# A change to a kernel

A Trainium2 kernel in raw Bass. Each change is traced through the code before it is run; then its result is given, and at the end why.

## The inputs

From the reference program:

~~~python
D_MODEL = 1024
BATCH = 1
SEQ = 1024
DEPTH = 2
CHUNK = 64
N_META = 16
HEAD_DIM = 64
N_GROUPS = 4
GROUP_W = D_MODEL // N_GROUPS
MIX_W = N_GROUPS * GROUP_W
CONV_K = 3
SWA_HEADS = GROUP_W // HEAD_DIM
SWA_KV_HEADS = SWA_HEADS // 2
SWA_GQA = SWA_HEADS // SWA_KV_HEADS
SWA_WINDOW = 128
SWA_WIN_CHUNKS = SWA_WINDOW // CHUNK
ROPE_THETA = 500000.0
ROPE_DIMS = HEAD_DIM // 4
RET_HEADS = GROUP_W // HEAD_DIM
RET_THETA = 10000.0
RET_EPS = 1e-6
RWKV_HEADS = GROUP_W // HEAD_DIM
DECAY_LORA = 32
A_LORA = 32
V_LORA = 32
G_LORA = 64
RWKV_GN_EPS = 64e-5
D_FF = 256 * round(8 * D_MODEL / 3 / 256)
LN_EPS = 1e-5
ALPHA = (2 * DEPTH) ** 0.25
BETA = (8 * DEPTH) ** -0.25
CONV_P = 3 * GROUP_W
SWA_P = SWA_HEADS * HEAD_DIM + 2 * SWA_KV_HEADS * HEAD_DIM
RET_P = 4 * GROUP_W
RWKV_SIZES = (GROUP_W, GROUP_W, GROUP_W, DECAY_LORA, A_LORA, G_LORA)
RWKV_P = sum(RWKV_SIZES)
IN_SIZES = (CONV_P, SWA_P, RET_P, RWKV_P)
IN_P = sum(IN_SIZES)
~~~

The reference program's inputs, by name, type and shape:

~~~text
x: float32 [1, 1024, 1024]
meta_tokens: float32 [16, 1024]
ln_in_g: float32 [1024]
ln_in_b: float32 [1024]
w_in: float32 [2, 1024, 3200]
conv_w: float32 [2, 3, 256]
swa_sinks: float32 [2, 4]
rwkv_mu: float32 [2, 896]
rwkv_w0: float32 [2, 256]
rwkv_w_up: float32 [2, 32, 256]
rwkv_a0: float32 [2, 256]
rwkv_a_up: float32 [2, 32, 256]
rwkv_g_up: float32 [2, 64, 256]
rwkv_k_k: float32 [2, 256]
rwkv_k_a: float32 [2, 256]
rwkv_r_k: float32 [2, 4, 64]
rwkv_gn_w: float32 [2, 256]
rwkv_gn_b: float32 [2, 256]
rwkv_v0: float32 [1, 256]
rwkv_v_down: float32 [1, 256, 32]
rwkv_v_up: float32 [1, 32, 256]
w_out: float32 [2, 1024, 1024]
ln1_g: float32 [2, 1024]
ln1_b: float32 [2, 1024]
ffn_w_up: float32 [2, 1024, 5632]
ffn_conv_w: float32 [2, 3, 5632]
ffn_w_down: float32 [2, 2816, 1024]
ln2_g: float32 [2, 1024]
ln2_b: float32 [2, 1024]
~~~

## The kernel

This version passes the check below. Parts that the changes do not touch are left out, as marked.

~~~python
from contextlib import ExitStack
import concourse.bass as bass
import numpy as np
from concourse import mybir
F32 = mybir.dt.float32
ALU = mybir.AluOpType
ACT = mybir.ActivationFunctionType
AX = mybir.AxisListType
DEPTH, D, META, SEQ = 2, 1024, 16, 1024
TOK = META + SEQ
P = 128
KD = D // P
D_FF = 2816
KF = D_FF // P
NUP = 2 * KF
HD = 64
ALPHA = (2 * DEPTH) ** 0.25
LN_EPS, RET_EPS, GN_EPS = 1e-5, 1e-6, 64e-5
# ... lines 19 to 22 left out
NCH = len(CHUNKS)
CW = CHUNKS[0][1]
NU = DEPTH * NCH
# ... lines 26 to 29 left out
def chunk_of(u):
    return CHUNKS[u % NCH]
# ... lines 32 to 48 left out
IN_TILES = ["lo", "r0", "r1", "k0", "k1", "v0", "v1", "cc0", "cx0", "cb0", "cc1", "cx1", "cb1",
            "rq0", "rq1", "rk0", "rk1", "rv0", "rv1", "rg0", "rg1", "sq0", "sq1", "sk", "sv"]
# ... lines 51 to 53 left out
RET_PART = ["rq0", "rq1", "rk0", "rk1", "rv0", "rv1", "rg0", "rg1"]
CONV_PART = ["cc0", "cx0", "cb0", "cc1", "cx1", "cb1"]
SWA_PART = ["sq0", "sq1", "sk", "sv"]
def input_part(u):
    if u == 0:
        return MIX_PART + RET_PART + SWA_PART + CONV_PART
    return MIX_PART + ([] if u == 1 else RET_PART) + CONV_PART + SWA_PART
def in_order(u):
# ... lines 62 to 71 stand in the diff
    return "lv1" if layer_of(u) else "ss1"
def small_by_vector(name):
    return name[0] == "b"
SMALL_AT, SMALL_FREED, SMALL_PREV = {}, {}, {}
_n = [0, 0]
for _u in range(NU):
    _last = {}
    for _name in small_order(_u):
        _n[small_by_vector(_name)] += 1
        SMALL_AT[_u, _name] = len(SMALL_AT)
        SMALL_FREED[_u, _name] = _n[small_by_vector(_name)]
# ... lines 83 to 85 left out
def all_blocks():
    out = [(0, name) for name in in_order(0)] + [(1, name) for name in RET_PART]
    for u in range(NU - 1):
        for m in range(KD):
            out.append((u, f"out{m}"))
            if u and m == 0:
                out.append((u - 1, "mean2"))
            if u and m == 4:
                out.append((u - 1, "var2"))
        out += [(u if name in ("mean1", "var1") else u + 1, name) for name in in_order(u + 1)]
        out += [(u, f"up{f}") for f in range(NUP)]
        if u == NU - 2:
            out += [(u + 1, f"out{m}") for m in range(KD)]
        for m in range(KD):
            out.append((u, f"dn{m}"))
            if u == NU - 2 and m in (0, 3):
                out.append((u + 1, "var1" if m else "mean1"))
    for f in range(NUP):
        out.append((NU - 1, f"up{f}"))
        if f in (0, LAST_VAR):
            out.append((NU - 2, "var2" if f else "mean2"))
    return out + [(NU - 1, f"dn{m}") for m in range(KD)]
def nth_norm(i):
    return {2 * NU - 3: 2 * NU - 2, 2 * NU - 2: 2 * NU - 3}.get(i, i)
LAST_VAR = 12
DOWN_ENDS = {(KF * m + KF - 1) // KD: m for m in range(KD)}
BLOCKS = all_blocks()
# ... lines 113 to 119 stand in the diff
    _n[by_vector(_name)] += 1
    FREED.append(_n[by_vector(_name)])
def all_uses():
    out = []
    for u, name in BLOCKS:
        l = layer_of(u)
        if name in IN_TILES:
            out.append((l, IN_TILES.index(name), u, name, None))
        elif name[:3] == "out":
            out.append((l, N_IN + int(name[3:]), u, name, None))
        elif name[:2] == "up":
            out.append((l, N_IN + KD + int(name[2:]), u, name, None))
        elif name == "dn0":
            out += [(l, N_IN + KD + NUP + q, u, f"dn{(8 * q + 7) // KF}", q) for q in range(KF)]
    return out
USES = all_uses()
LEVELS = 5
def levels_of(j):
    return 3 if j == 0 else LEVELS
def groups_of(u):
    tiles = tiles_of(u)
    return [tiles[:1], tiles[1:]] if u % NCH == 0 else [tiles]
def nth_group(u, i):
# ... lines 143 to 149 stand in the diff
    C_AT[_c] = sum(C_SIZES[m] for m in C_AT)
NC_COLS = sum(C_SIZES.values())
P_SIZES = dict(mu=7, w0=2, a0=2, v0=2, k_k=2, k_a=2, r_k=2, gn_w=2, gn_b=2, conv=6, ffn=3 * NUP, sink=4,
               up=256, vdown=64, vup=256, ln1=2 * KD, ln2=2 * KD)
P_AT = {}
for _c, _s in P_SIZES.items():
    P_AT[_c] = sum(P_SIZES[m] for m in P_AT)
NP_COLS = sum(P_SIZES.values())
ROW = {name: i for i, name in enumerate(
    ["lo", "r0", "r1", "k0", "k1", "v0", "v1", "q0", "q1", "b0", "b1", "lg0", "lg1", "bo0", "bo1", "pr0", "pr1",
     "rq0", "rq1", "rk0", "rk1", "rv0", "rv1", "rg0", "rg1", "qd0", "qd1", "sq0", "sq1"])}
# ... lines 161 to 167 stand in the diff
    for _ in main:
        for side in sides:
            next(side, None)
def together(main, *sides):
    alongside(main, *sides)
    rest(*sides)
def rest(*sides):
    live = list(sides)
    while live:
        live = [side for side in live if next(side, "ended") != "ended"]
# ... lines 178 to 190 left out
def build(nc, x, meta, weights, params, ln_in, ln_rows, consts, tables, out):
    with ExitStack() as ctx:
        def sb(name, cols):
            return ctx.enter_context(nc.sbuf_tensor(name, [P, cols], F32))
# ... lines 195 to 197 left out
        rows = sb("rows", NROW * (CW + 2))[:, :].rearrange("p (r t) -> p r t", r=NROW)
# ... lines 199 to 204 left out
        gT = sb("gT", KF * CW)[:, :].rearrange("p (k t) -> p k t", k=KF)
        raw = sb("raw", 4 * (CW + 2))[:, :].rearrange("p (r t) -> p r t", r=4)
# ... lines 207 to 218 left out
        tab = sb("tab", 4 * CW)[:, :].rearrange("p (k t) -> p k t", k=4)
# ... lines 220 to 240 left out
        def c(name, n=None):
            a = C_AT[name]
            return con[:, a:a + (n or C_SIZES[name])]
# ... lines 244 to 249 left out
        def row(name, n, a=0):
            return rows[:, ROW[name], 2 + a:2 + a + n]
        def row2(name, n, a=0):
            return rows[:, ROW[name + "0"]:ROW[name + "0"] + 2, 2 + a:2 + a + n]
        def temp(name, n):
            return gT[:, TEMP[name], 0:n]
        def temp2(name, n):
            return gT[:, TEMP[name + "0"]:TEMP[name + "0"] + 2, 0:n]
        ident = c("ident")
        eps_ln, eps_ret, eps_gn = (con[:, C_AT["eps"] + i:C_AT["eps"] + i + 1] for i in range(3))
        psum = ctx.enter_context(nc.psum_tensor("psum", [P, 8, 512], F32))
        def bank(b):
            return psum[:, b, :]
# ... lines 263 to 271 left out
        sd_end, rstd_end, warm = small_cols(2), small_cols(2), small_cols(1)
        mx, nm, rsum, es, den, rden, sk4 = (small_cols(4) for _ in range(7))
        def sem(name):
# ... lines 275 to 281 stand in the diff
            "w_y", "w_yc", "w_cent", "w_sq", "w_ssq", "w_sd", "w_norm", "w_yT", "w_yTc", "w_mix",
            "r_tr", "r_kc", "r_vc", "r_sc", "r_sm", "r_state", "r_o", "r_oc", "r_ssq", "r_sd", "r_mix",
            "a_kept", "a_window", "a_vt", "a_vtc", "a_sc", "a_scm", "a_max", "a_exp", "a_es", "a_pn", "a_pt", "a_ptc",
# ... lines 285 to 294 left out
            return hT[:, :, TILES[j][0]:TILES[j][0] + P]
        def load_input(j, eng):
            src = x[0, P * (j - 1):P * j, :] if j else meta
# ... lines 298 to 303 stand in the diff
            return [(cc, min(n, HD), slice(HD * cc, HD * cc + min(n, HD))) for cc in range(max(n // HD, 1))]
        def znew_before(nth):
            return sum(1 if i % NT == 0 else 2 for i in range(nth))
        def end_bank(i, m):
            return bank(R0 + 2 * i + m // 4)[:, (m % 4) * P:(m % 4 + 1) * P]
        def last_tiles():
            return [(u, j, off) for u in range(NU - NCH, NU) for j, off, n in tiles_of(u) if j]
        @block.sync
        def _(sp):
            first = C_AT["first_end"]
# ... lines 314 to 317 left out
            for i, (l, which, u, name, q) in enumerate(USES):
                if i >= SLOTS:
                    _, _, u0, name0, q0 = USES[i - SLOTS]
                    if q0 is None or q0 in (10, 21):
                        sp.wait_ge(S["blk"], AT[u0, name0] + 1)
# ... lines 323 to 329 left out
                if name == ("rg1" if u == 1 else "lo"):
                    t0, n = chunk_of(u)
                    if u:
                        sp.wait_ge(S["a_rope"], 3 * u)
                        sp.wait_ge(S["r_rope"], 4 * u)
                    sp.dma_start(tab[:, :, 0:n], tables[:, :, t0:t0 + n]).then_inc(S["tab_loaded"], 16)
                if 5 < i < 5 + NT - 2:
                    load_input(i - 3, sp)
                if name == "up0" and u == NU - 1:
                    sp.wait_ge(S["blk"], AT[NU - 1, "out7"] + 1)
# ... lines 340 to 343 left out
        def _(g):
            g.memset(last7[:, :, :], 0.0).then_inc(S["init"], 1)
            g.memset(YW[:, :], 0.0).then_inc(S["init"], 1)
            g.memset(kbuf[:, :, :], 0.0).then_inc(S["init"], 1)
# ... lines 348 to 355 stand in the diff
                    TTg = TT.rearrange("p i h m s -> p (i h) m s")[:n, :m, :, :w]
                    unit = c("i64")[:n, None, :w].broadcast_to([n, m, w])
                    g.wait_ge(S["w_mask1"], g_ + 1)
                    g.tensor_tensor(S1g, S1g, unit, ALU.add).then_inc(S["w_unit"], 1)
# ... lines 360 to 363 left out
                    g.tensor_tensor(TTg[:, :, 0], TTg[:, :, 0], unit, ALU.add).then_inc(S["w_pool"], 1)
            def store(u):
                for i, (uu, j, off) in enumerate(last_tiles()):
                    if uu == u:
                        if u == NU - 1:
                            g.wait_ge(S["end_tile"], j - NT + 3)
                        else:
# ... lines 371 to 379 stand in the diff
            store(NU - 1)
            for b in range(2):
                g.wait_ge(s_out[b], 16 * (len(last_tiles()) // 2))
        @block.scalar
        def _(a):
            act = a.activation
            def evac(u, name, dst, func=ACT.Copy, bias=None, parts=P):
                i, n = AT[u, name], width(u, name)
                a.wait_ge(S["blk"], i + 1)
                kw = {} if bias is None else dict(bias=bias[:parts])
                act(dst[:parts], psum[:parts, i % 2, :n], func, **kw).then_inc(S["evA"], 1)
# ... lines 391 to 412 left out
            def ln_affine(i):
# ... lines 414 to 416 left out
                for m in range(KD):
                    a.wait_ge(S["ln_norm"], KD * nth_norm(i) + m + 1)
                    act(hT[:, m, t0:t0 + n], hT[:, m, t0:t0 + n], ACT.Identity, bias=gb[:, KD + m:KD + m + 1],
                        scale=gb[:, m:m + 1]).then_inc(S["ln_hT"], 1)
            def small(u, name, dst, func=ACT.Copy, bias=None, parts=P):
# ... lines 422 to 424 left out
                act(dst[:parts], psum[:parts, SMALL_BANK[name], :n], func, **kw).then_inc(S["smallA"], 1)
            def project(u):
                n, l = chunk_of(u)[1], layer_of(u)
                squares = ln_squares(2 * (u - 1)) if u else iter(())
                def feature(name):
                    i = AT[u, name]
                    a.wait_ge(S["blk"], i + 1)
                    act(last7[:, u % 2, MIXED.index(name):MIXED.index(name) + 1], psum[:, i % 2, n - 1:n], ACT.Copy)
                    act(row(name, n), psum[:, i % 2, :n], ACT.Copy).then_inc(S["evA"], 1)
# ... lines 434 to 439 left out
                for i, name in enumerate(input_part(u)):
                    if u == 0 and i >= RWKV_START:
                        yield
                    if i == 2:
                        a.wait_ge(S["mixed"], 7 * u + 1)
                        act(row("lo", n)[0:32], row("lo", n)[0:32], ACT.Tanh).then_inc(S["lo_act"], 1)
                        act(row("lo", n)[64:128], row("lo", n)[64:128], ACT.Sigmoid).then_inc(S["lo_act"], 1)
                    if u and i == 10:
                        evac(u - 1, "var1", rstdT[:, :span_of(u - 1, 0)[1]], ACT.Sqrt, eps_ln)
                    if name in MIX_PART:
# ... lines 450 to 460 stand in the diff
                            small(u, f"lw{ct}", temp(f"s{ct}", n), ACT.Sigmoid, pc(u, "w0", ct))
                            small(u, f"la{ct}", temp(f"la{ct}", n), ACT.Sigmoid, pc(u, "a0", ct))
                            small(u, f"lg{ct}", row(f"lg{ct}", n))
                    if i in (4, 5):
                        a.wait_ge(S["kx"], 2 * u + i - 3)
                        act(temp(f"m6{i - 4}", n), row(f"q{i - 4}", n), ACT.Square).then_inc(S["ksq"], 1)
                    if i == 6:
                        small(u, "ss0", temp("m70", n), ACT.Sqrt)
                        small(u, "ss1", temp("m71", n), ACT.Sqrt)
                    advance(squares, 2 if 2 <= i < 6 else 8 if i == 6 else 0)
                    if l and i == 7:
                        small(u, "lt", temp("lt", n), parts=32)
                    if l and i == 8:
                        for ct in range(2):
                            small(u, f"lv{ct}", temp(f"lv{ct}", n), ACT.Sigmoid, pc(u, "v0", ct))
                    if i == 9:
                        a.wait_ge(S["cum"], 2 * u + 2)
                        act(temp2("m7", n), temp2("m6", n), ACT.Exp, scale=-DECAY_SCALE).then_inc(S["dexp"], 1)
                        act(temp2("s", n), temp2("m6", n), ACT.Exp, scale=DECAY_SCALE).then_inc(S["dexp"], 1)
# ... lines 480 to 483 left out
            def values(u):
                n = chunk_of(u)[1]
                i, first = AT[u, "sv"], n - 2 * P
                a.wait_ge(S["a_kept"], u + 1)
                a.wait_ge(S["blk"], i + 1)
# ... lines 489 to 508 stand in the diff
                act(y[:, :, 0], even[:n, 0:128].rearrange("p (t k) -> p t k", t=2), ACT.Copy)
                return act(y[:, :, 1], odd[:n, 0:128].rearrange("p (t k) -> p t k", t=2), ACT.Copy)
            def rwkv(u):
                for gi, group in enumerate(groups_of(u)):
                    g_, ng, n, j0 = nth_group(u, gi), len(group), group[0][2], group[0][0]
# ... lines 514 to 516 left out
                    act(BK[:n, :ng], psum[:n, R0:R0 + 2 * ng:2, :].rearrange("p i (t m k) -> p i t m k", t=2, m=2),
                        ACT.Copy).then_inc(S["w_trc"], 1)
                    for i in range(ng):
                        act(Vt[i][:n], bank(R1 + 2 * i)[:n, 0:256], ACT.Copy)
                    act(X[:n, :ng, :, 0:HD], psum[:n, R1:R1 + 2 * ng:2, 256:512].rearrange("p i (h k) -> p i h k", h=4),
                        ACT.Copy).then_inc(S["w_trc"], 1)
# ... lines 523 to 526 left out
                    for l in range(levels_of(j0)):
# ... lines 528 to 530 left out
                        act(TT.rearrange("p i h m s -> p (i h) m s")[:n, :4 * ng, m0:, :w],
                            psum[:n, R0 + m0:R0 + 2, 0:256 * ng].rearrange("p m (h s) -> p h m s", s=HD)[:, :, :, :w],
                            ACT.Copy).then_inc(S["w_ttc"], 1)
                        if l == 0:
                            a.wait_ge(S["w_lkv"], g_ + 1)
                            act(Xg[:, :, HD:], bank(R3)[:n, 0:256 * ng].rearrange("p (h k) -> p h k", k=HD),
                                ACT.Copy).then_inc(S["w_lkvc"], 1)
                        yield
                    a.wait_ge(S["w_au"], g_ + 1)
                    act(Xg, psum[:n, R2:R2 + ng, :].rearrange("p i (h k) -> p (i h) k", h=4), ACT.Copy).then_inc(S["w_auc"], 1)
                    yield
                    for j, off, n in group:
# ... lines 543 to 547 left out
                        act(Fs[:, :nch], psum[:, R0:R0 + nch, 128:256].rearrange("p c (t k) -> p c t k", t=2),
                            ACT.Copy).then_inc(S["w_fc"], 1)
# ... lines 550 to 561 left out
                act(ws2[:, :4 * nt], ws1[:, :4 * nt], ACT.Sqrt, bias=eps_gn, scale=1.0 / HD).then_inc(S["w_sd"], 1)
                yield
                yield
                for i, (j, off, n) in enumerate(tiles_of(u)):
                    a.wait_ge(S["w_yT"], nth_tile(u, j) + 1)
                    act(mixT[:, 6:8, off:off + n], bank(R0 + i)[:, 0:256].rearrange("p (t s) -> p t s", t=2)[:, :, :n],
                        ACT.Copy).then_inc(S["w_yTc"], 1)
                yield
                yield
            def side(u):
                tiles = tiles_of(u)
                before, n = tiles_before(u), chunk_of(u)[1]
                for i, (j, off, n_) in enumerate(tiles):
                    nth = before + i
                    a.wait_ge(S["r_kc"], nth + 1)
                    act(rVt[:n_], bank(BX)[:n_, 256:512], ACT.Copy).then_inc(S["r_vc"], 1)
# ... lines 578 to 582 left out
                    act(mixT[:, 4:6, off:off + n_], o, ACT.Copy).then_inc(S["r_oc"], 1)
                    yield
                a.wait_ge(S["r_ssq"], u + 1)
                act(rsd[:, :, :n], psum[:, BX:BX + 2, :n], ACT.Sqrt, bias=eps_ret, scale=1.0 / HD).then_inc(S["r_sd"], 1)
# ... lines 587 to 592 left out
                act(Vw[:WIN - P, :, 1], vt[:WIN - P, :, 1], ACT.Copy).then_inc(S["a_vtc"], 1)
                yield
                for i, (j, off, n_) in enumerate(tiles):
# ... lines 596 to 605 left out
                    for m in range(2 if j else 1):
                        rows_m = min(w - P * m, P)
                        ins = act(PT[:rows_m, m, :, :n_], bank(BX + m).rearrange("p (h s) -> p h s", h=4)[:rows_m, :, :n_],
                                  ACT.Copy)
# ... lines 610 to 612 left out
                    act(mixT[:, 2:4, off:off + n_], bank(BX)[:, 0:2 * n_].rearrange("p (g s) -> p g s", g=2),
                        ACT.Copy).then_inc(S["a_mix"], 1)
                    yield
            def finish_tiles(u):
                for i, (uu, j, off) in enumerate(last_tiles()):
                    if uu == u:
                        a.wait_ge(S["end_T"], 2 * i + 1)
                        if i >= 2:
                            a.wait_ge(s_out[i % 2], 16 * (i // 2))
                        act(obuf[:, i % 2, 0:512], bank(BX), ACT.Copy).then_inc(S["end_a"], 1)
                        yield
# ... lines 624 to 629 stand in the diff
                for f in range(NUP):
                    i, buf = AT[u, f"up{f}"], raw[:, f % 4, :]
                    if NUP * u + f >= 4:
                        a.wait_ge(S["fconv"], NUP * u + f - 3)
                    act(buf[:, 0:2], last2[:, (u - 1) % 2, f, :] if u % NCH else c("zero"), ACT.Copy)
                    a.wait_ge(S["blk"], i + 1)
                    act(last2[:, u % 2, f, :], psum[:, i % 2, n - 2:n], ACT.Copy)
                    act(buf[:, 2:2 + n], psum[:, i % 2, :n], ACT.Copy).then_inc(S["evA"], 1)
# ... lines 638 to 641 left out
            def last_norms(u):
# ... lines 643 to 646 left out
                evac(u, "var2", rstdT[:, :span_of(u, 1)[1]], ACT.Sqrt, eps_ln)
# ... lines 648 to 682 left out
        def _(pe):
# ... lines 684 to 690 left out
            def bank_free(i):
                if i >= 2:
                    pe.wait_ge(freed_sem(i - 2), FREED[i - 2])
            def transpose(dst, src, n):
                return pe.transpose(dst, src, ident[:n, :n])
            def feature(u, name, pairs, steps_after=()):
                i, n = AT[u, name], width(u, name)
                bank_free(i)
                for k, (lhsT, rhs) in enumerate(pairs):
                    ins = mm(psum[:, i % 2, :n], lhsT, rhs, start=k == 0, stop=k == len(pairs) - 1)
                    if k in steps_after:
                        yield
                ins.then_inc(S["blk"], 1)
# ... lines 704 to 706 left out
            def small(u, name, pairs, parts=P):
                prev, b, n = SMALL_PREV[u, name], SMALL_BANK[name], chunk_of(u)[1]
                if prev:
                    pe.wait_ge(S["smallV" if small_by_vector(prev) else "smallA"], SMALL_FREED[u, prev])
# ... lines 711 to 724 left out
            def input_tile(j):
# ... lines 726 to 732 left out
                if j in (3, 4):
                    pe.wait_ge(S["smallA"], SMALL_FREED[0, last_small(0)])
                elif j >= 5:
# ... lines 736 to 741 left out
            def project(u):
                n, h, l = chunk_of(u)[1], h_of(u), layer_of(u)
# ... lines 744 to 752 left out
                    pe.wait_ge(S["ln_hT"], KD * (2 * (u - NCH) + 2))
                for i, name in enumerate(input_part(u)):
                    if u and i == 2:
# ... lines 756 to 764 stand in the diff
                        for ct in range(2):
                            for tag, base, rank in (("lw", 0, 32), ("la", 32, 32), ("lg", 64, 64)):
                                small(u, f"{tag}{ct}",
                                      [(up[base:base + rank, ct * P:(ct + 1) * P], row("lo", n)[base:base + rank])])
                    if i == 6:
                        pe.wait_ge(S["ksq"], 2 * u + 2)
                        for ct in range(2):
                            small(u, f"ss{ct}", [(c("ones"), temp(f"m6{ct}", n))])
                    if l and i == 7:
                        pe.wait_ge(S["mixed"], 7 * u + 7)
                        small(u, "lt", [(vdown[:, 32 * ct:32 * ct + 32], row(f"v{ct}", n)) for ct in range(2)], parts=32)
                    if l and i == 8:
                        pe.wait_ge(S["smallA"], SMALL_FREED[u, "lt"])
                        for ct in range(2):
                            small(u, f"lv{ct}", [(vup[0:32, ct * P:(ct + 1) * P], temp("lt", n)[0:32])])
                    if i == 10:
# ... lines 781 to 790 stand in the diff
                pe.wait_ge(S["in_hT"], tiles_of(u)[-1][0] + 1)
                for name in RET_PART:
                    yield from dense(u, name, h_of(u), (3,))
# ... lines 794 to 854 left out
            def rwkv(u):
                first = 1 + ROW["lo"]
                pe.wait_ge(S["smallV"], SMALL_FREED[u, "bo1"])
                for gi, group in enumerate(groups_of(u)):
# ... lines 859 to 865 left out
                    if ng == 2:
                        pe.wait_ge(S["smallA"], SMALL_FREED[u, last_small(u)])
# ... lines 868 to 876 left out
                    def scores(tag, b, col, off):
                        for ct in range(2):
                            for hh in range(2):
                                for cc, w, cs in chunks_in(n):
                                    a0, pb = 2 + off + HD * cc, HD * hh
                                    dst = bank(b + hh)[:, col:col + 256].rearrange("p (t m s) -> p t m s", t=2, m=2)
# ... lines 883 to 906 left out
                    if gi == 0:
                        pe.wait_ge(S["smallA"], SMALL_FREED[u, last_small(u)])
# ... lines 909 to 972 left out
            def side(u):
# ... lines 974 to 983 left out
                pe.wait_ge(S["r_rope"], 4 * u + 4)
                pe.wait_ge(S["r_qd"], 2 * u + 2)
                pe.wait_ge(S["evA"], FREED[AT[u, "rv1"]])
                pe.wait_ge(S["smallA"], SMALL_FREED[u, last_small(u)])
# ... lines 988 to 1037 left out
                pe.wait_ge(S["a_rope"], 3 * u + 3)
# ... lines 1039 to 1065 left out
            def finish_tiles(u):
                for i, (uu, j, off) in enumerate(last_tiles()):
                    if uu == u:
                        pe.wait_ge(S["ln_hT"], KD * (nth_norm(2 * u + 1) + 1))
                        pe.wait_ge(S["a_mix"], tiles_before(min(u + 2, NU - 1)) + len(tiles_of(min(u + 2, NU - 1))))
# ... lines 1071 to 1080 left out
            def mixer_out(u):
# ... lines 1082 to 1084 left out
                pe.wait_ge(S["conv"], 2 * u + 2)
# ... lines 1086 to 1101 left out
            def down(u):
                n = span_of(u, 1)[1]
                first = span_of(u, 0)[1] - n
                for q in range(KF):
                    w = next_slot()
                    for e in range(KD):
# ... lines 1108 to 1111 left out
                        if m == 0:
                            pe.wait_ge(S["glu"], KF * u + k + 1)
                        ins = mm(psum[:, i % 2, :n], w[:, e * P:(e + 1) * P], gT[:, k, first:first + n], start=k == 0, stop=k == KF - 1)
                        if k == KF - 1:
                            ins.then_inc(S["blk"], 1)
# ... lines 1117 to 1127 left out
            def to_tokens(u, m):
                pe.wait_ge(S["evV"], FREED[AT[u, f"dn{m}"]])
# ... lines 1130 to 1165 left out
        def _(v):
            tt, ts, stt = v.tensor_tensor, v.tensor_scalar, v.scalar_tensor_tensor
            done = [0]
            def step(ins):
                ins.then_inc(S["vec"], 1)
                done[0] += 1
                return done[0]
            def after(k):
                v.wait_ge(S["vec"], k)
            def read_out(u, name):
                v.wait_ge(S["evA"], FREED[AT[u, name]])
# ... lines 1177 to 1201 left out
            def residual(u, m, ph):
# ... lines 1203 to 1205 left out
                v.wait_ge(S["blk"], i + 1)
                stt(x, x, ALPHA, psum[:, i % 2, :n], ALU.mult, ALU.add).then_inc(S["evV"], 1)
                if m == 0 or (u, ph) == (NU - 1, 1):
                    return
                v.wait_ge(S["evV"], FREED[i])
                if m > 1:
                    v.wait_ge(S["dm_sum"], 7 * inst + m - 1)
                tt(xs, hT[:, 0, t0:t0 + n] if m == 1 else xs, x, ALU.add).then_inc(S["dm_sum"], 1)
            def ln_center(i):
# ... lines 1215 to 1218 left out
                v.wait_ge(S["blk"], b + 1)
                v.tensor_copy(meanT[:, :n], psum[:, b % 2, :n]).then_inc(S["evV"], 1)
                v.wait_ge(S["evV"], FREED[b])
                for m in range(KD + 2):
# ... lines 1223 to 1225 left out
                    if m >= 3:
# ... lines 1227 to 1230 left out
                        tt(sqsum[:, :n], sqb[:, 0, :n] if q == 1 else sqsum[:, :n], sqb[:, q % 3, :n],
                           ALU.add).then_inc(S["ln_sqs"], 1)
# ... lines 1233 to 1244 left out
            def project(u):
# ... lines 1246 to 1250 left out
                if c0:
                    v.memset(rows[:, 0:7, 1], 0.0).then_inc(S["halo7"], 1)
                else:
                    v.tensor_copy(rows[:, 0:7, 1], last7[:, (u - 1) % 2, :]).then_inc(S["halo7"], 1)
                v.wait_ge(S["halo7"], u + 1)
                def mix(name):
# ... lines 1257 to 1263 left out
                    stt(row(name, n), d, pc(u, "mu", mu_at[name]), row(name, n), ALU.mult, ALU.add).then_inc(S["mixed"], 1)
                    return 7 * u + i + 1
                def key_scale(ct, k):
                    v.wait_ge(S["mixed"], k)
                    ts(row(f"q{ct}", n), row(f"k{ct}", n), pc(u, "k_k", ct), None, ALU.mult).then_inc(S["kx"], 1)
                def short_conv(ct):
# ... lines 1270 to 1285 left out
                    tt(y, y, temp(f"cb{ct}", n), ALU.mult).then_inc(S["conv"], 1)
# ... lines 1287 to 1289 left out
                def chain_a():
                    v.wait_ge(S["smallA"], SMALL_FREED[u, "ss1"])
# ... lines 1292 to 1304 left out
                    for ct in range(2):
                        k = step(stt(b_[ct], q_[ct], -1.0, a_[ct], ALU.mult, ALU.mult))
                        v.tensor_tensor_scan(m6[ct], reset, s_[ct], 0.0, ALU.mult, ALU.add).then_inc(S["cum"], 1)
# ... lines 1308 to 1310 left out
                def values_mix():
                    if l:
                        v.wait_ge(S["smallA"], SMALL_FREED[u, "lv1"])
# ... lines 1314 to 1321 left out
                        for ct in range(2):
                            k = step(tt(val[ct], val[ct], d[ct], ALU.add))
                    else:
                        k = step(v.tensor_copy(vfirst[:, :, t0:t0 + n], row2("v", n)))
                    after(k)
                def chain_b():
# ... lines 1328 to 1340 left out
                        qv = q_[ct][:, first:].rearrange("p (c s) -> p c s", s=HD)
                        mv = m7[ct][:, first:].rearrange("p (c s) -> p c s", s=HD)
                        k = step(tt(qv[:, :, 1:], qv[:, :, 1:], mv[:, :, :HD - 1], ALU.mult))
# ... lines 1344 to 1355 stand in the diff
                    if i == 2:
                        advance(center, 1)
                    if name in MIX_PART:
# ... lines 1359 to 1362 left out
                    if i == 7:
                        chain_a()
                    if i == 9:
# ... lines 1366 to 1372 stand in the diff
                    if name in ("cb0", "cb1"):
                        short_conv(int(name[2]))
                    if name == "sq0":
# ... lines 1376 to 1384 stand in the diff
                        if c0:
                            k = step(v.tensor_copy(kbuf[:, :, 0:META], temp("sk", n)[:, None, 0:META].broadcast_to([P, 2, META])))
                        after(k)
                        v.tensor_copy(kbuf[:, 1, META:KPAD], kbuf[:, 0, WIN - HD:])
                        v.tensor_copy(vbuf[:, 1, META:KPAD], vbuf[:, 0, WIN - HD:]).then_inc(S["a_window"], 1)
                    yield
                yield
# ... lines 1392 to 1416 stand in the diff
                            step(tt(row(f"qd{i}", META), row(name, META), qd[:, i, 0:META], ALU.mult))
                        tt(row(f"qd{i}", n - first, first).rearrange("p (c s) -> p c s", s=P),
                           row(name, n - first, first).rearrange("p (c s) -> p c s", s=P),
                           qd[:, i, None, :].broadcast_to([P, 2, P]), ALU.mult).then_inc(S["r_qd"], 1)
            def project_retention(u):
                for _ in RET_PART:
                    yield
                    yield
            def tile_out(u, j, off, n):
# ... lines 1426 to 1436 left out
                k = step(tt(GT, psum[:, R0:R0 + 2, 0:128].rearrange("p c (t k) -> p c t k", t=2),
                            c("i64")[:, None, None, :].broadcast_to([P, 2, 2, HD]), ALU.add))
                ev = ET.rearrange("p t (c s) -> p t c s", c=2)
                tt(ET.rearrange("p t (c s) -> p c t s", c=2),
                   psum[:, R0:R0 + 2, 256:384].rearrange("p c (t s) -> p c t s", t=2),
                   row2("r", n, off).rearrange("p t (c s) -> p c t s", c=2), ALU.add).then_inc(S["w_gt1"], 1)
# ... lines 1443 to 1452 left out
                for cc in range(2):
                    v.wait_ge(S["w_z"], layer_of(u) * 2 * (NT - 1) + ci + cc)
                    tt(Zb[:, (ci + cc + 1) % 2], bank(R0)[:, 0:128].rearrange("p (t k) -> p t k", t=2), Fs[:, cc],
                       ALU.add).then_inc(S["w_znew"], 1)
                    yield
                yield
            def rwkv(u):
# ... lines 1460 to 1509 left out
                tt(Y3, Y3, wide(ws3), ALU.add).then_inc(S["w_cent"], 1)
                yield
                v.wait_ge(S["w_sq"], u + 1)
                v.tensor_reduce(ws1[:, :4 * nt], ysq[:, :256 * nt].rearrange("p (g k) -> p g k", k=HD),
                                AX.X, ALU.add).then_inc(S["w_ssq"], 1)
# ... lines 1515 to 1523 left out
                for ct in range(2):
# ... lines 1525 to 1527 left out
                    stt(m, m, pc(u, "gn_b", ct), row(f"lg{ct}", n), ALU.add, ALU.mult).then_inc(S["w_mix"], 1)
                yield
            def side(u):
# ... lines 1531 to 1569 left out
                for i, (j, off, n_) in enumerate(tiles):
# ... lines 1571 to 1586 left out
                    tt(sk4[:n_], sink[:n_], nm[:n_], ALU.add).then_inc(S["a_max"], 1)
# ... lines 1588 to 1625 left out
            def up(u):
                n = span_of(u, 0)[1]
                def glu(m):
                    v.wait_ge(S["g_silu"], KF * u + m + 1)
                    tt(gT[:, m, :n], gT[:, m, :n], tmpG[:, m % 2, :n], ALU.mult).then_inc(S["glu"], 1)
                for f in range(NUP):
                    m, s = divmod(f, 2)
                    src, w = raw[:, f % 4, :], layer_of(u) * NP_COLS + P_AT["ffn"] + 3 * f
                    y = tmpG[:, m % 2, :n] if s else gT[:, m, :n]
                    v.wait_ge(S["evA"], FREED[AT[u, f"up{f}"]])
# ... lines 1636 to 1639 left out
                    stt(y, src[:, 0:n], par[:, w:w + 1], y, ALU.mult, ALU.add).then_inc(S["fconv"], 1)
# ... lines 1641 to 1671 left out
            def norm_by_tokens():
# ... lines 1673 to 1677 left out
                for i in range(2):
# ... lines 1679 to 1687 left out
                    stt(obuf[:, i, :], obuf[:, i, :], rstd_end[:, i:i + 1], mix_flat[:, D:2 * D],
                        ALU.mult, ALU.add).then_inc(S["end_tile"], 1)
# ... lines 1690 to 1696 left out
            rest(w_next, s_next)
            for u in range(NU - 1):
# ... lines 1699 to 1701 left out
                rest(project(u + 1))
                sides = [rwkv(u + 1), chain(side(u + 1), *later_inputs(u, input_tile), finish_tiles(u - 1))]
                if u < NU - 2:
                    together(chain(up(u), down(u)), *sides)
                else:
                    together(up(u), *sides)
                    mixer_out(u + 1)
                    rest(down(u))
            together(chain(up(NU - 1), down(NU - 1)), last_norms(NU - 2))
            norm_by_tokens()
def constants():
    con = np.zeros((P, NC_COLS), np.float64)
    def put(name, a):
        a = np.asarray(a, np.float64).reshape(a.shape[0], -1)
        con[:a.shape[0], C_AT[name]:C_AT[name] + a.shape[1]] = a
    i = np.arange(P)
# ... lines 1718 to 1729 stand in the diff
    lv = []
    for l in range(LEVELS):
        b = 2 << l
        lv.append(((t6 // (2 * b) == s6 // (2 * b)) & (t6 % (2 * b) >= b) & (s6 % (2 * b) < b)) + e6)
    put("lvl", np.stack(lv, 1))
    pair = t6 // 2 == s6 // 2
    put("m2", (pair & (t6 > s6)) * 1.0)
    put("m2T", (pair & (t6 < s6)) + e6)
    put("i64", np.eye(HD)[i % HD])
    reset = np.ones((P, CW))
    reset[:, 0] = 0
    reset[:, META::HD] = 0
    put("reset", reset)
    put("mean", np.full((P, P), 1.0 / D))
    gam = np.array([1 - 2.0 ** (-5 - h) for h in range(4)])
    put("dmask", np.stack([np.where(s >= t, gam[h] ** (s - t).clip(0), 0) * HD ** -0.5 for h in range(4)], 1))
    gp = np.stack([gam[2 * ct + i // HD] for ct in range(2)], 1)
    put("qdec", gp[:, :, None] ** (i[None, None, :] + 1))
    gf = np.repeat(gam, HD)[None, :]
    put("kdec", gf ** (P - 1 - i[:, None]) * HD ** -0.5)
    put("kdecM", gf ** (META - 1 - np.arange(META)[:, None]) * HD ** -0.5)
    put("glen", gp ** P)
    u = np.arange(192)[None, :]
    band = np.where(np.where(t < 64, u < 128, u >= 64), 0.0, NEG)
    put("swmask", np.concatenate([np.zeros((P, META)), band], 1))
    put("swmask1", np.concatenate([np.zeros((P, META)), np.full((P, HD), NEG), band[:, HD:]], 1))
    put("eps", np.tile([LN_EPS, RET_EPS, GN_EPS], (P, 1)))
    pos = np.arange(TOK, dtype=np.float32)
    def rope(dim, theta):
        inv = (1.0 / (np.float32(theta) ** (np.arange(0, dim, 2, dtype=np.float32) / np.float32(dim)))).astype(np.float32)
        ang = (pos[None, :] * inv[:, None]).astype(np.float32).astype(np.float64)
        return np.cos(ang), np.sin(ang)
# ... lines 1762 to 1772 stand in the diff
    w_in = a["w_in"]
    off = {"cb": 0, "cc": 256, "cx": 512, "sq": 768, "sk": 1024, "sv": 1152, "rq": 1280, "rk": 1536, "rv": 1792,
           "rg": 2048, "r": 2304, "k": 2560, "v": 2816, "lo": 3072}
    w = np.empty((DEPTH, UNIQUE, P, 1024), np.float32)
    for n, name in enumerate(IN_TILES):
# ... lines 1778 to 1784 stand in the diff
    for g in range(2):
        chan[G + g * P:G + (g + 1) * P] = G + (2 * (np.arange(P) // HD) + g) * HD + np.arange(P) % HD
    w[:, N_IN:N_IN + KD] = a["w_out"][:, chan].reshape(DEPTH, KD, P, KD, P).transpose(0, 3, 2, 1, 4).reshape(DEPTH, KD, P, 1024)
# ... lines 1788 to 1791 left out
    p = np.zeros((DEPTH, P, NP_COLS), np.float32)
    def put(name, v):
        p[:, :v.shape[1], P_AT[name]:P_AT[name] + v.shape[2]] = v
    def cols(v):
        return v.reshape(DEPTH, -1, P).transpose(0, 2, 1)
    put("mu", cols(a["rwkv_mu"]))
    for name, key in (("w0", "rwkv_w0"), ("a0", "rwkv_a0"), ("k_k", "rwkv_k_k"), ("k_a", "rwkv_k_a"),
                      ("r_k", "rwkv_r_k"), ("gn_w", "rwkv_gn_w"), ("gn_b", "rwkv_gn_b")):
        put(name, cols(a[key]))
    last = [max(l - 1, 0) for l in range(DEPTH)]
    put("v0", cols(a["rwkv_v0"][last]))
    put("conv", a["conv_w"].reshape(DEPTH, 3, 2, P).transpose(0, 3, 2, 1).reshape(DEPTH, P, 6))
    put("ffn", a["ffn_conv_w"].reshape(DEPTH, 3, 2, KF, P).transpose(0, 4, 3, 2, 1)
# ... lines 1805 to 1814 left out
    return dict(x=a["x"], meta=a["meta_tokens"], weights=w, params=p, ln_in=ln_in, ln_rows=ln_rows, consts=con, tables=tables)
# ... lines 1816 to 1825 left out
~~~

## The check

Each version is built for the chip and then run in the instruction-level simulator with its race detector on. The run must end, and the outputs must be finite and agree with the reference within bounds. A version can fail by a data race, a semaphore race, a deadlock, NaN or inf, wrong values, a read of memory that it has not written, or a refusal by the build. The simulator fills memory that was never written with NaN and refuses most reads of bytes that still belong to an earlier tile.

## Change 1, to the kernel above

~~~diff
--- before.py
+++ after.py
@@ -62,10 +62,9 @@
     out = []
     for i, name in enumerate(input_part(u)):
         out += (["mean1"] if u and i == 2 else []) + (["var1"] if u and i == 10 else [])
-        out += ["tq0", "sv", "tq1", "tk"] if name == "sv" else [name]
+        out.append(name)
     return out
 SMALL_BANK = dict(lw0=2, la0=3, lg0=4, lw1=5, la1=6, lg1=7, ss0=2, ss1=3, lt=4, lv0=5, lv1=6, bo0=2, bo1=3)
-ROTATED = ("rq0", "rq1", "rk0", "rk1")
 def small_order(u):
     return [name for name in SMALL_BANK if layer_of(u) or name not in ("lt", "lv0", "lv1")]
 def last_small(u):
@@ -113,7 +112,7 @@
 AT = {key: i for i, key in enumerate(BLOCKS)}
 assert len(AT) == len(BLOCKS)
 def by_vector(name):
-    return name[:3] in ("out", "mea") or name[:2] in ("dn", "tq", "tk")
+    return name[:3] in ("out", "mea") or name[:2] == "dn"
 FREED = []
 _n = [0, 0]
 for _u, _name in BLOCKS:
@@ -143,7 +142,7 @@
     return layer_of(u) * (NCH + 1) + (u % NCH + 1 if u % NCH else i)
 def levels_before(group):
     return sum(levels_of(0 if g % (NCH + 1) == 0 else 1) for g in range(group))
-C_SIZES = dict(ident=128, eps=3, zero=2, first_end=0, ones=128, permS=128, maskML=2 * HD, lvl=LEVELS * HD,
+C_SIZES = dict(ident=128, eps=3, zero=2, first_end=0, ones=128, maskML=2 * HD, lvl=LEVELS * HD,
                m2=HD, m2T=HD, i64=HD, reset=CW, mean=128, dmask=512, qdec=256, kdec=256, kdecM=256, glen=4, swmask=208, swmask1=208)
 C_AT = {}
 for _c, _s in C_SIZES.items():
@@ -161,7 +160,7 @@
 NROW = len(ROW)
 MIXED = ["lo", "r0", "r1", "k0", "k1", "v0", "v1"]
 TEMP = dict(d0=0, d1=1, p0=2, p1=3, sk=4, cc1=5, cx1=6, cb1=7, cc0=8, cx0=9, cb0=10, lv0=11, lv1=12, lt=13,
-            rot0=5, rot1=6, rot2=7, rot3=8, m70=14, m71=15, m60=16, m61=17, s0=18, s1=19, la0=20, la1=21)
+            m70=14, m71=15, m60=16, m61=17, s0=18, s1=19, la0=20, la1=21, tq0=18, tq1=19, tk=20)
 KPAD = META + HD
 WIN = KPAD + P
 def alongside(main, *sides):
@@ -275,7 +274,7 @@
             return ctx.enter_context(nc.semaphore(name))
         S = {name: sem(name) for name in (
             "blk", "evA", "evV", "small", "smallA", "smallV", "down_k", "mixed", "halo7", "lo_act", "kx", "ksq", "rkp", "cum", "dexp",
-            "conv", "vec", "r_rope", "r_qd", "a_rope", "fconv", "g_silu", "glu",
+            "conv", "vec", "r_turn", "a_turn", "k_turn", "r_rope", "r_qd", "a_rope", "fconv", "g_silu", "glu",
             "dm_sum", "ln_cent", "ln_sq", "ln_sqs", "ln_rstd", "ln_norm", "ln_hT",
             "w_tr", "w_trc", "w_s1", "w_s2", "w_mask1", "w_mask2", "w_t0", "w_unit", "w_pool", "w_y1", "w_y1m", "w_tt",
             "w_ttc", "w_lkv", "w_lkvc", "w_au", "w_auc", "w_get", "w_gt1", "w_gts", "w_ets", "w_fc", "w_z", "w_znew",
@@ -298,6 +297,8 @@
             eng.dma_start(input_rows(j), src.rearrange("s (k d) -> s k d", k=KD)).then_inc(s_x[j], 16)
         def later_inputs(u, input_tile):
             return [input_tile(j) for j, _, _ in tiles_of(u + 2)] if u + 2 < NCH else []
+        def turned(a, b):
+            return [(a[32 * g:32 * g + 32], b[32 * (g ^ 1):32 * (g ^ 1) + 32]) for g in range(4)]
         def freed_sem(i):
             return S["evV" if by_vector(BLOCKS[i][1]) else "evA"]
         def chunks_in(n):
@@ -348,8 +349,25 @@
             g.memset(vbuf[:, :, :], 0.0).then_inc(S["init"], 1)
             g.memset(PCp, 1.0).then_inc(S["init"], 1)
             g.wait_ge(S["in_con"], 16)
+            def turn_retention(u):
+                n, r = chunk_of(u)[1], ROW["rq0"]
+                g.wait_ge(S["r_rope"], 4 * u)
+                g.wait_ge(S["evA"], FREED[AT[u, "rk1"]])
+                for dst, src in turned(raw[:, 0:4, 0:n], rows[:, r:r + 4, 2:2 + n]):
+                    g.dma_start(dst, src).then_inc(S["r_turn"], 16)
+            def turn_attention(u):
+                n, r, t = chunk_of(u)[1], ROW["sq0"], TEMP["tq0"]
+                g.wait_ge(S["smallV"], SMALL_FREED[u, "bo1"])
+                g.wait_ge(S["evA"], FREED[AT[u, "sq1"]])
+                for dst, src in turned(gT[:, t:t + 2, 0:n], rows[:, r:r + 2, 2:2 + n]):
+                    g.dma_start(dst, src).then_inc(S["a_turn"], 16)
+                g.wait_ge(S["evA"], FREED[AT[u, "sk"]])
+                for dst, src in turned(temp("tk", n), temp("sk", n)):
+                    g.dma_start(dst, src).then_inc(S["k_turn"], 16)
             def rwkv(u):
                 for gi, group in enumerate(groups_of(u)):
+                    if u == 0 and gi == 1:
+                        turn_attention(0)
                     g_, m, n = nth_group(u, gi), 4 * len(group), group[0][2]
                     w, last = min(n, HD), nth_tile(u, group[-1][0])
                     S1g = S1.rearrange("p i h m s -> p (i h) m s")[:n, :m, 1, :w]
@@ -371,9 +389,12 @@
                             g.wait_ge(S["end_a"], i + 1)
                             g.wait_ge(S["end_v"], i + 1)
                         g.dma_start(out[0, P * (j - 1):P * j, :], obuf[:, i % 2, :]).then_inc(s_out[i % 2], 16)
+            turn_retention(0)
             rwkv(0)
             for u in range(NU):
                 if u + 1 < NU:
+                    turn_retention(u + 1)
+                    turn_attention(u + 1)
                     rwkv(u + 1)
                 if u - 1 >= NU - NCH:
                     store(u - 1)
@@ -450,11 +471,9 @@
                         feature(name)
                     elif name == "sv":
                         values(u)
-                    elif name in RET_PART:
-                        retention_feature(u, name)
+                    elif name in ("rg0", "rg1"):
+                        evac(u, name, row(name, n), ACT.Silu)
                     else:
-                        if name == CONV_PART[0]:
-                            a.wait_ge(S["r_rope"], 4 * u + 4)
                         evac(u, name, temp(name, n) if name in CONV_PART or name == "sk" else row(name, n))
                     if i == 3:
                         for ct in range(2):
@@ -489,20 +508,12 @@
                 if first:
                     act(vbuf[:, :, 0:META], psum[:, i % 2, None, 0:META].broadcast_to([P, 2, META]), ACT.Copy)
                 act(vbuf[:, :, KPAD:], psum[:, i % 2, first:n].rearrange("p (b s) -> p b s", b=2), ACT.Copy).then_inc(S["evA"], 1)
-            def retention_feature(u, name):
-                n, i = chunk_of(u)[1], AT[u, name]
-                if name in ROTATED:
-                    a.wait_ge(S["blk"], i + 1)
-                    for g in range(4):
-                        act(temp(f"rot{ROTATED.index(name)}", n)[32 * g:32 * g + 32],
-                            psum[32 * (g ^ 1):32 * (g ^ 1) + 32, i % 2, :n], ACT.Copy, scale=1.0 if g % 2 else -1.0)
-                evac(u, name, row(name, n), ACT.Silu if name[1] == "g" else ACT.Copy)
             def project_retention(u):
-                a.wait_ge(S["conv"], 2 * u)
+                n = chunk_of(u)[1]
                 a.wait_ge(S["r_mix"], u)
                 for name in RET_PART:
                     yield
-                    retention_feature(u, name)
+                    evac(u, name, row(name, n), ACT.Silu if name[1] == "g" else ACT.Copy)
                     yield
             def heads_out(Y, i, n, even, odd):
                 y = Y[:n, i * 256:(i + 1) * 256].rearrange("p (t h k) -> p t h k", t=2, h=2)
@@ -624,6 +635,8 @@
                         yield
             def ffn(u):
                 n = span_of(u, 0)[1]
+                if u + 1 < NU:
+                    a.wait_ge(S["r_rope"], 4 * (u + 1) + 4)
                 def silu(m):
                     a.wait_ge(S["fconv"], NUP * u + 2 * m + 2)
                     act(tmpG[:, m % 2, :n], tmpG[:, m % 2, :n], ACT.Silu).then_inc(S["g_silu"], 1)
@@ -756,9 +769,6 @@
                         ln_mean(2 * (u - 1))
                     if u and i == 10:
                         ln_var(2 * (u - 1))
-                    if name == "sv":
-                        pe.wait_ge(S["evA"], FREED[AT[u, "sq1"]])
-                        rest(feature(u, "tq0", [(c("permS"), row("sq0", n))]))
                     yield from dense(u, name, h, (3,) if u == 0 and i >= RWKV_START else ())
                     if i == 3:
                         pe.wait_ge(S["lo_act"], 2 * u + 2)
@@ -781,10 +791,6 @@
                         pe.wait_ge(S["rkp"], 2 * u + 2)
                         for ct in range(2):
                             small(u, f"bo{ct}", [(c("ones"), temp(f"la{ct}", n))])
-                    if name == "sv":
-                        pe.wait_ge(S["evA"], FREED[AT[u, "sk"]])
-                        rest(feature(u, "tq1", [(c("permS"), row("sq1", n))]))
-                        rest(feature(u, "tk", [(c("permS"), temp("sk", n))]))
                     yield
                 yield
             def project_retention(u):
@@ -1344,12 +1350,12 @@
                     after(k)
                     for ct in range(2):
                         tt(row(f"bo{ct}", n), product_out(u, f"bo{ct}"), row(f"v{ct}", n), ALU.mult).then_inc(S["smallV"], 1)
-                def rotate_swa(i, src, name):
-                    b = AT[u, name]
-                    v.wait_ge(S["blk"], b + 1)
-                    p_ = rotate(u, i, src, psum[:, b % 2, :n], 2, "evV")
-                    v.wait_ge(S["evV"], FREED[b])
-                    tt(src, src, p_, ALU.add).then_inc(S["a_rope"], 1)
+                def rotate_swa(i, x, t):
+                    v.wait_ge(S["k_turn" if i == 2 else "a_turn"], 64 * (u + 1))
+                    step(tt(x, x, tab[:, 2, :n], ALU.mult))
+                    k = step(tt(t, t, tab[:, 3, :n], ALU.mult))
+                    after(k)
+                    tt(x, x, t, ALU.add).then_inc(S["a_rope"], 1)
                 for i, name in enumerate(input_part(u)):
                     if u == 0 and i >= RWKV_START:
                         yield
@@ -1366,7 +1372,7 @@
                         values_mix()
                     if i == 10:
                         chain_b()
-                    if name == "rv0":
+                    if name == "rg1":
                         rotations(u)
                     if u and i == 12:
                         ln_normalize(2 * (u - 1))
@@ -1376,9 +1382,9 @@
                         v.tensor_copy(kbuf[:, 0, META:KPAD], kbuf[:, 1, WIN - HD:])
                         v.tensor_copy(vbuf[:, 0, META:KPAD], vbuf[:, 1, WIN - HD:]).then_inc(S["a_kept"], 1)
                     if name == "sv":
-                        rotate_swa(0, row("sq0", n), "tq0")
-                        rotate_swa(1, row("sq1", n), "tq1")
-                        rotate_swa(2, temp("sk", n), "tk")
+                        rotate_swa(0, row("sq0", n), temp("tq0", n))
+                        rotate_swa(1, row("sq1", n), temp("tq1", n))
+                        rotate_swa(2, temp("sk", n), temp("tk", n))
                         read_out(u, "sv")
                         v.wait_ge(S["a_rope"], 3 * u + 3)
                         k = step(v.tensor_copy(kbuf[:, :, KPAD:], temp("sk", n)[:, first:].rearrange("p (b s) -> p b s", b=2)))
@@ -1392,25 +1398,18 @@
             def product_out(u, name):
                 v.wait_ge(S["small"], SMALL_AT[u, name] + 1)
                 return psum[:, SMALL_BANK[name], :chunk_of(u)[1]]
-            def rotate(u, i, src, perm, table, freed):
-                n = chunk_of(u)[1]
-                p_ = temp(f"p{i % 2}", n)
-                k = step(tt(src, src, tab[:, table, :n], ALU.mult))
-                tt(p_, perm, tab[:, table + 1, :n], ALU.mult).then_inc(S[freed], 1)
-                after(k)
-                return p_
             def rotations(u):
                 n, c0 = chunk_of(u)[1], u % NCH == 0
                 first = META if c0 else 0
                 v.wait_ge(S["tab_loaded"], 16 * (u + 1))
                 qd = c("qdec").rearrange("p (t s) -> p t s", t=2)
-                v.wait_ge(S["evA"], FREED[AT[u, "rk1"]])
-                for i, name in enumerate(ROTATED):
-                    x, turned = row(name, n), temp(f"rot{i}", n)
+                v.wait_ge(S["r_turn"], 64 * (u + 1))
+                for i, name in enumerate(["rq0", "rq1", "rk0", "rk1"]):
+                    x, t = row(name, n), raw[:, i, 0:n]
                     step(tt(x, x, tab[:, 0, :n], ALU.mult))
-                    k = step(tt(turned, turned, tab[:, 1, :n], ALU.mult))
-                    after(k)
-                    tt(x, x, turned, ALU.add).then_inc(S["r_rope"], 1)
+                    k = step(tt(t, t, tab[:, 1, :n], ALU.mult))
+                    after(k)
+                    tt(x, x, t, ALU.add).then_inc(S["r_rope"], 1)
                     if i < 2:
                         v.wait_ge(S["r_rope"], 4 * u + i + 1)
                         if c0:
@@ -1718,12 +1717,6 @@
     t, s = i[:, None], i[None, :]
     put("ident", np.eye(P))
     put("ones", (t // HD == s // HD) * 1.0)
-    rotS = np.zeros((P, P))
-    for b in range(0, P, HD):
-        for d in range(HD // 8):
-            rotS[b + d + HD // 8, b + d] = -1
-            rotS[b + d, b + d + HD // 8] = 1
-    put("permS", rotS)
     t6, s6 = t % HD, s[:, :HD]
     e6 = (t6 == s6) * 1.0
     put("maskML", np.stack([s6 >= t6, s6 > t6], 1) * 1.0)
@@ -1762,11 +1755,13 @@
     cr, sr = rope(HD, 10000.0)
     ca, sa = rope(HD // 4, 500000.0)
     idx = i % HD
-    cosR, sinR = cr[idx % 32], sr[idx % 32]
+    sign = np.where(idx < HD // 2, -1.0, 1.0)[:, None]
+    cosR, sinR = cr[idx % 32], sign * sr[idx % 32]
     cosS, sinS = np.ones((P, TOK)), np.zeros((P, TOK))
-    m = idx < 16
-    cosS[m], sinS[m] = ca[idx[m] % 8], sa[idx[m] % 8]
+    m = idx % 32 < 8
+    cosS[m], sinS[m] = ca[idx[m] % 32], (sign * sa[idx % 8])[m]
     return con.astype(np.float32), np.stack([cosR, sinR, cosS, sinS], 1).astype(np.float32)
+HEAD_ORDER = np.concatenate([np.arange(8), np.arange(16, 40), np.arange(8, 16), np.arange(40, HD)])
 def lay_out(i):
     a = {k: np.asarray(v) for k, v in i.items()}
     G = 256
@@ -1778,7 +1773,9 @@
         tag, ct = (name, 0) if name in ("lo", "sk", "sv") else (name[:-1], int(name[-1]))
         cols = off[tag] + ct * P + np.arange(P)
         if tag == "sq":
-            cols = off[tag] + np.concatenate([ct * HD + np.arange(HD), (ct + 2) * HD + np.arange(HD)])
+            cols = off[tag] + np.concatenate([ct * HD + HEAD_ORDER, (ct + 2) * HD + HEAD_ORDER])
+        if tag == "sk":
+            cols = off[tag] + np.concatenate([HEAD_ORDER, HD + HEAD_ORDER])
         t = w_in[:, :, cols]
         w[:, n] = t.reshape(DEPTH, KD, P, P).transpose(0, 2, 1, 3).reshape(DEPTH, P, 1024)
     chan = np.arange(D)
~~~

### Trace

1. Hunks in order.
 - `in_order`: blocks `tq0`, `tq1`, `tk` leave; `sv` is a plain block. `ROTATED` goes. `by_vector` loses tq/tk.
 - `C_SIZES`: `permS` goes. `TEMP`: `rot0..3` go; `tq0=18`, `tq1=19`, `tk=20` come, shared with `s0`, `s1`, `la0`.
 - Semaphores `r_turn`, `a_turn`, `k_turn`; helper `turned`.
 - Pool: `turn_retention` (rows `rq0..rk1` to `raw[:, 0:4]`) and `turn_attention` (rows `sq0..1` to gT 18-19, `sk` to gT 20), placed before or inside `rwkv`.
 - ScalarE: `retention_feature` becomes `evac`; waits on `r_rope` at `cc0` and `conv` in `project_retention` go; `ffn` gains an `r_rope` wait.
 - PE: the three permutation features and their waits go.
 - VectorE: `rotate_swa` and `rotations` multiply the turned copy; `rotations` moves from `rv0` to `rg1`.
 - Host: signed sine tables, `HEAD_ORDER` columns for `sq` and `sk`.

2. Blocks. Could the changed numbering break PSUM banks 0 and 1? `AT` and `FREED` are recomputed from `BLOCKS`, and every printed reader uses `i % 2` with `AT`. `bank_free` waits `freed_sem(i - 2)`, again computed. Removing three blocks a unit flips parity for later blocks, consistently on PE, ScalarE and VectorE. All features removed from PE have their readers removed on VectorE. No printed line still names `tk` or `permS`. C_AT offsets are recomputed too; `first_end` stands before `permS`, so the first part of the constants is unchanged.

3. `turned`: g=0 gives a[0:32] from b[32:64]; g=1 gives a[32:64] from b[0:32]; g=2 gives a[64:96] from b[96:128]; g=3 gives a[96:128] from b[64:96]. All 128 partitions are written. Shapes are [32, 4, n], [32, 2, n] and [32, n], equal on both sides; `raw` and `rows` are both `CW + 2` wide, so columns 0..n and 2..2+n fit. The partition is dim 0 throughout, as the Trainium skill's DMA page requires. F32 to F32, SBUF to SBUF, plain copies issued from Pool: legal.

4. Semaphore counts. Each turn posts four DMAs of 16, so 64 a unit. VectorE waits `64 * (u + 1)`: 64, 128, ..., 64·NU. The skill's DMA page warns that DMAs sharing a semaphore can fill each other's counts below the full sum. Can unit u+1 supply part of unit u's 64? `turn_retention(u+1)` waits `r_rope >= 4(u+1)`, which VectorE raises only after its `r_turn` wait for u. `turn_attention(u+1)` waits `smallV` at `bo1` of u+1, raised by VectorE after `rotate_swa` of u; its later k DMAs are behind that wait too. So each wait is met only by all four DMAs.

5. `raw`, first trips. u=0: first write, four rows, before any `up`. u=1: `g.wait_ge(S["r_rope"], 4)` puts it behind VectorE's reads for u=0. `up(0)` then has ScalarE overwrite `raw`: `a.wait_ge(S["r_rope"], 8)` precedes its first copy, and the eighth `r_rope` comes with the last add reading `raw[:, 3]`. Does that wait come before its setter on VectorE? The call of `rotations(1)` is in left-out lines. The removed `cc0` wait demanded `r_rope >= 8` inside ScalarE's `project(1)`, before `up(0)`, so the call came before `up(0)` there.

6. `raw`, middle trip u=2. `turn_retention(2)` must follow all reads by `up(0)`. Pool waits `evA` at `rk1` of u=2. ScalarE reaches that after `ffn(0)`, whose `silu(m)` waits `fconv >= 2m + 2`; with m=21 that is 44, the last `fconv` of unit 0. ScalarE's own writes of `raw` precede in its strict FIFO. The ordering also covers source rows: `rq0..rk1` have all increased `evA` by `rk1`. Last trip: u=7 is bracketed by `ffn(6)`'s wait for 32; `ffn(7)` has no next unit and follows in program order.

7. gT 18-20. Who last uses `s0`, `s1`, `la0` in unit u? ScalarE writes `s` at i==9; `la` feeds the `bo` matmuls at i==10. Pool waits `smallV` at `bo1`, which VectorE increments after `after(k)` and after the `bo` product has arrived, so the PE reads of `la0` and the chain's stepped operations are complete. Could `rwkv(u)` read those rows later? For u>=1 it runs alongside `up(u - 1)`, which overwrites all of gT, so it cannot rely on them. The earlier `down(u - 2)` reads of gT precede the project writes. Closed.

8. After the reads: `rotate_swa` ends with `a_rope`, count 3u+3. For u=0, ScalarE writes `s0` again in `project(1)`. ScalarE first passes `side(0)`, whose PE partner waits `a_rope >= 3`, which orders it. VectorE's own `up` writes follow its reads.

9. Reads of the new copies. `rotate_swa(0)` and `(1)` wait `a_turn`; Pool issued those after `evA` at `sq1`, so both the row and the turned row are visible. `rotate_swa(2)` waits `k_turn`, issued after `evA` at `sk`. The in-place `x * tab` starts only after the DMA has read x. Same-engine read-after-write: `after(k)` covers both products, since `vec` counts both steps. `tab` is covered by `tab_loaded` in the earlier `rotations(u)`; the next table load waits `a_rope` and `r_rope`.

10. Pool order and deadlock. For u>=1, Pool does turns before `rwkv(u)`, and `project(u)` is run to the end by `rest` before `rwkv(u)` starts on the engines. `store(u - 1)` stands after `rwkv(u + 1)` and needs `finish_tiles(u - 1)`, which ends in iteration u, before `project(u + 2)`. No cycle.

11. u=0 is tighter. Order is `turn_retention(0)`, group 0, `turn_attention(0)`, group 1. VectorE blocks at `sv` (i=18) until group 0's Pool work has passed; Pool then holds group 1 until `sk` (i=17) is evacuated. Would an engine block on group 1 before `sk`, or on `sv` before group 0's masks? The Pool work of group 0 is early (`w_mask1`, then the additions), and group 0 has three levels, `w_au` and `tile_out` after it, so there is room for both. `RWKV_START` and most rwkv yields are left out, so this cannot be counted. The split at `gi == 1` fits both demands.

12. Moving `rotations` to `rg1`: i=14 for u>=2, now after `ln_normalize` at i=12. `ln_normalize` does not use rotated rows, and Pool's wait for `rk1` (i=10) is met without VectorE's rotation. ScalarE's dropped `r_rope` wait guarded `rot0..3` over `cc1..cc0`, which no longer exist; the dropped `conv` wait guarded the same rows.

13. Values. Retention: partitions with idx<32 formerly took minus the partner; now `sign=-1` sits in `sinR`. Equal. SWA: `HEAD_ORDER` has 8+24+8+24=64 entries; position p<8 holds dim p, position 32+p holds dim 8+p, so a turn by 32 pairs them. `idx % 32 < 8` selects both; `ca[idx % 32]` indexes 0..7; `sa[idx % 8]` likewise, with minus on the first half, as `rotS[b+d+8, b+d] = -1` gave. Elsewhere cos is 1 and sin 0 over finite copies. `sq` and `sk` share the permutation within each head, so scores are unchanged; `sv` and output channels keep their order.

14. Weighing: no space growth, no unwritten read, no fault in the arithmetic. The riskiest new access is the DMA into `raw`, closed by `a.wait_ge(S["r_rope"], 4 * (u + 1) + 4)` and by `evA` at `rk1`. The remaining doubt is the u=0 interleaving in step 11, which would be a deadlock. The forecast is a pass.

Verdict before the run: it passes the check (chance of passing: 80 in 100).

### Result

The version passed the check. It also gave the right result on a Trainium2 chip.

## Why change 1 passed

A near version failed with a semaphore race:

~~~text
SemaphoreRace: DVE (I-19807) waits for semaphore $118 a_turn >= 64, which can be met by Pool (I-1691) (incremented it to 16), Pool (I-1692) (incremented it to 32), Pool (I-1693) (incremented it to 48), Pool (I-1694) (incremented it to 64) and also by Pool (I-1696) (incremented it to 80), Pool (I-1697) (incremented it to 96), Pool (I-1698) (incremented it to 112), Pool (I-1699) (incremented it to 128): on hardware the wait may pass after either.
~~~

From that version to this one:

~~~diff
--- before.py
+++ after.py
@@ -275,5 +275,5 @@
         S = {name: sem(name) for name in (
             "blk", "evA", "evV", "small", "smallA", "smallV", "down_k", "mixed", "halo7", "lo_act", "kx", "ksq", "rkp", "cum", "dexp",
-            "conv", "vec", "r_turn", "a_turn", "r_rope", "r_qd", "a_rope", "fconv", "g_silu", "glu",
+            "conv", "vec", "r_turn", "a_turn", "k_turn", "r_rope", "r_qd", "a_rope", "fconv", "g_silu", "glu",
             "dm_sum", "ln_cent", "ln_sq", "ln_sqs", "ln_rstd", "ln_norm", "ln_hT",
             "w_tr", "w_trc", "w_s1", "w_s2", "w_mask1", "w_mask2", "w_t0", "w_unit", "w_pool", "w_y1", "w_y1m", "w_tt",
@@ -364,5 +364,5 @@
                 g.wait_ge(S["evA"], FREED[AT[u, "sk"]])
                 for dst, src in turned(temp("tk", n), temp("sk", n)):
-                    g.dma_start(dst, src).then_inc(S["a_turn"], 16)
+                    g.dma_start(dst, src).then_inc(S["k_turn"], 16)
             def rwkv(u):
                 for gi, group in enumerate(groups_of(u)):
@@ -1352,5 +1352,5 @@
                         tt(row(f"bo{ct}", n), product_out(u, f"bo{ct}"), row(f"v{ct}", n), ALU.mult).then_inc(S["smallV"], 1)
                 def rotate_swa(i, x, t):
-                    v.wait_ge(S["a_turn"], 128 * u + (128 if i == 2 else 64))
+                    v.wait_ge(S["k_turn" if i == 2 else "a_turn"], 64 * (u + 1))
                     step(tt(x, x, tab[:, 2, :n], ALU.mult))
                     k = step(tt(t, t, tab[:, 3, :n], ALU.mult))
~~~

The place most likely to break was the completion count of the Pool turns. One unit needs four DMAs for the two `sq` rows and four for `sk`, and nothing orders one DMA's increments behind another's. The near version put all eight on `a_turn` and had `rotate_swa(0)` wait for 64 in unit 0. The message shows that wait met by Pool I-1691 to I-1694 and also by I-1696 to I-1699, so VectorE could go on with a `tq` row not yet landed.

The passing version posts the second four by `.then_inc(S["k_turn"], 16)` and waits `S["k_turn" if i == 2 else "a_turn"], 64 * (u + 1)`. Each count is then reached only when all four of its DMAs have completed. Across units, `turn_attention(u + 1)` waits for `smallV` at `bo1` of the next unit, which VectorE increments after its turn waits of unit `u`. `r_turn` is held by `g.wait_ge(S["r_rope"], 4 * u)`.

The rule is the message's, and the DMA page of the Trainium skill states it too: DMAs in flight on one semaphore can fill each other's counts.

`raw` is kept by `a.wait_ge(S["r_rope"], 4 * (u + 1) + 4)` before `ffn` overwrites it.

The trace in hindsight. The forecast was right. Step 4 decided it: it counted four DMAs of 16 to each turn, asked whether the next unit could fill part of the 64, and closed that by the waits of the next unit. It did not say that `sq` and `sk` on one semaphore would race, which is the fault that `k_turn` removes.

Step 2 is false where it says "No printed line still names `tk`": `TEMP` has `tk=20` and `turn_attention` uses `temp("tk", n)`; only the block of that name is gone.

Step 5 inferred the place of the `rotations(1)` call from a removed wait, since the call itself is left out. Step 7 asserted the order of `down(u - 2)` without a line. Step 11 guessed at the interleaving of unit 0, whose yields are left out; the pass in the simulator and the right result on the chip settle that it does not deadlock there.

To carry over. When several groups of DMAs feed waits of different counts, check that no wait below the full sum can be met by a later group that nothing orders behind that wait or behind the increments it counts. Separate semaphores keep the groups apart.
